# A change to a kernel

A Trainium2 kernel in raw Bass. Each change is traced through the code before it is run; then its result is given, and at the end why.

## The inputs

From the reference program:

~~~python
D_MODEL = 1024
BATCH = 1
SEQ = 1024
DEPTH = 1
FFN_HIDDEN = 2816
H_A = 4
DK_A = 128
DV_A = 256
CONV_W = 4
CHUNK = 64
H_B = 8
DH_B = 128
SB_BLOCK = 128
PLE_DIM = 256
LN_EPS = 1e-5
DEEPNORM_ALPHA = (2 * DEPTH) ** 0.25
DEEPNORM_BETA = (8 * DEPTH) ** -0.25
A_QK_W = 2 * H_A * DK_A
A_V_W = H_A * DV_A
A_O_W = H_A * DV_A
B_QKV_W = 3 * H_B * DH_B
GATE_W = 2 * D_MODEL
SPLIT_IDX = list(np.cumsum([A_QK_W, A_V_W, A_O_W, H_A, H_A, B_QKV_W]))
N_IN = A_QK_W + A_V_W + A_O_W + 2 * H_A + B_QKV_W + GATE_W
kernel_name = "hybrid_mlstm_stickbreaking_macaron_deepnorm"
_drawn_inputs = setup_inputs
def setup_inputs(seed: int = 0) -> dict:
    key = jax.random.key(seed)
    ks = jax.random.split(key, 20)
    f32 = jnp.float32
    def dense(k, shape, fan_in, scale=1.0):
        return jax.random.normal(k, shape, f32) * (scale * fan_in ** -0.5)
    x = jax.random.normal(ks[0], (BATCH, SEQ, D_MODEL), f32)
    p = jax.random.normal(ks[1], (DEPTH, BATCH, SEQ, PLE_DIM), f32)
    ln_g = 1.0 + 0.02 * jax.random.normal(ks[2], (DEPTH, 4, D_MODEL), f32)
    ln_b = 0.02 * jax.random.normal(ks[3], (DEPTH, 4, D_MODEL), f32)
    ffn_wg = dense(ks[4], (DEPTH, 2, D_MODEL, FFN_HIDDEN), D_MODEL)
    ffn_wu = dense(ks[5], (DEPTH, 2, D_MODEL, FFN_HIDDEN), D_MODEL)
    ffn_wd = dense(ks[6], (DEPTH, 2, FFN_HIDDEN, D_MODEL), FFN_HIDDEN, DEEPNORM_BETA)
    w_in = dense(ks[7], (DEPTH, D_MODEL, N_IN), D_MODEL)
    b_in = 0.01 * jax.random.normal(ks[8], (DEPTH, N_IN), f32)
    b_forget = jnp.linspace(3.0, 6.0, H_A, dtype=f32)[None, :] + 0.1 * jax.random.normal(ks[9], (DEPTH, H_A), f32)
    conv_w = dense(ks[10], (DEPTH, CONV_W, A_QK_W), CONV_W)
    conv_b = 0.01 * jax.random.normal(ks[11], (DEPTH, A_QK_W), f32)
    mh_norm_g = 1.0 + 0.02 * jax.random.normal(ks[12], (DEPTH, H_A, DV_A), f32)
    w_branch_a = dense(ks[13], (DEPTH, A_V_W, D_MODEL), A_V_W)
    w_branch_b = dense(ks[14], (DEPTH, H_B * DH_B, D_MODEL), H_B * DH_B)
    w_mix_out = dense(ks[15], (DEPTH, D_MODEL, D_MODEL), D_MODEL, DEEPNORM_BETA)
    w_ple = dense(ks[16], (DEPTH, PLE_DIM, D_MODEL), PLE_DIM, DEEPNORM_BETA)
    w_ple_gate = dense(ks[17], (DEPTH, D_MODEL, D_MODEL), D_MODEL)
    b_ple_gate = 0.01 * jax.random.normal(ks[18], (DEPTH, D_MODEL), f32)
    return {"x": x, "p": p, "ln_g": ln_g, "ln_b": ln_b, "ffn_wg": ffn_wg, "ffn_wu": ffn_wu,
            "ffn_wd": ffn_wd, "w_in": w_in, "b_in": b_in, "b_forget": b_forget, "conv_w": conv_w,
            "conv_b": conv_b, "mh_norm_g": mh_norm_g, "w_branch_a": w_branch_a,
            "w_branch_b": w_branch_b, "w_mix_out": w_mix_out, "w_ple": w_ple,
            "w_ple_gate": w_ple_gate, "b_ple_gate": b_ple_gate}
def setup_inputs(seed=0):
    import zlib
    import numpy as np
    out = dict(_drawn_inputs(seed))
    spreads = {}
    factors = {'b_in': 6.098, 'conv_b': 8.0, 'mh_norm_g': 31.255, 'b_ple_gate': 57.248}
    for name, (base, spread) in spreads.items():
        noise = np.random.default_rng([zlib.crc32(name.encode()), seed]).standard_normal(out[name].shape)
        drawn = base * np.exp(spread * noise) if base else spread * noise
        out[name] = __import__('jax').numpy.asarray(drawn.astype(out[name].dtype))
    for name, factor in factors.items():
        out[name] = (out[name] * factor).astype(out[name].dtype)
    return out
~~~

## The kernel

This version passes the check below. Parts that the changes do not touch are left out, as marked.

~~~python
import concourse.bass as bass
from concourse import mybir
from contextlib import ExitStack
F32 = mybir.dt.float32
F32R = mybir.dt.float32r
ACT = mybir.ActivationFunctionType
ALU = mybir.AluOpType
P = 128
D = 1024
T = 1024
KC = D // P
TT = T // P
PC = 1024
FFN_F = 2816
FC = FFN_F // P
FI = FC // 2
H_A, DK_A, DV_A, CONV_W = 4, 128, 256, 4
H_B, DH_B = 8, 128
NAT = 3072
NG = NAT // 512
NQA = 2 * H_A
NTC = 32
TC_Q, TC_K, TC_GA, TC_GB = 0, 8, 16, 24
NTA = 2 * H_B
# ... lines 25 to 31 stand in the diff
B_QA = B_IF + 1
B_TA = B_QA + NQA
B_TB = B_TA + NTA
B_BR = B_TB + NTC - NTA
B_MIX = B_BR + 2 * 2 * KC
B_FFN2 = B_MIX + KC
B_PLE = B_FFN2 + 6 * FI
N_PIECES = B_PLE + KC
# ... lines 40 to 46 left out
    return out
MU = triangle_units(False)
# ... lines 49 to 55 stand in the diff
        FP = ctx.enter_context(nc.sbuf_tensor("fp", [P, 16064], F32))
        RP = ctx.enter_context(nc.sbuf_tensor("rp", [P, 37120], F32R))
        PS = [ctx.enter_context(nc.psum_tensor(f"bank{b}", [P, 512], F32)) for b in range(8)]
        made = {}
        def sem(name):
            if name not in made:
                made[name] = ctx.enter_context(nc.semaphore(name))
            return made[name]
        def fv(base, n):
            return FP[:, base:base + n]
        def rv(base, n):
            return RP[:, base:base + n]
        raw = [fv(0, PC), fv(PC, PC)]
# ... lines 69 to 85 left out
        X = FP[:, X0:X0 + 8192].rearrange("p (t n) -> p t n", t=TT)
        G0 = X0 + 8192
        lng_t, lnb_t = fv(G0, D), fv(G0 + D, D)
        T0 = G0 + 2048
        W0 = X0
        XH = RP[:, 0:8192].rearrange("p (k n) -> p k n", k=KC)
        XL = RP[:, 8192:16384].rearrange("p (k n) -> p k n", k=KC)
        R2 = 16384
        R3 = 32768
        TRI = rv(36864, P)
        TRIC = rv(36992, P)
        def seg(base):
            return rv(base, PC), rv(base + PC, PC)
        fseg = [seg(R2 + 2048 * s) for s in range(6)]
        cseg = [seg(R3 + 2048 * s) for s in range(2)]
        raw_in = [sem("raw_in0"), sem("raw_in1")]
        w_hi = sem("w_hi")
        w_split = sem("w_split")
# ... lines 104 to 110 left out
        def hi_piece(act, n0, step, hi):
            act.wait_ge(raw_in[n0 % 2], 16 * (n0 // 2) + 8 * step + 16)
            nc.scalar.copy(hi, raw[n0 % 2]).then_inc(w_hi, 1)
        def lo_piece(pool, n0, step, hi, lo):
            pool.wait_ge(w_hi, n0 + step + 1)
            nc.gpsimd.tensor_tensor(lo, raw[n0 % 2], hi, ALU.subtract).then_inc(w_split, 1)
        def three(pe, ps, lh, ll, rh, rl, start, stop, skip=False):
            nc.tensor.matmul(ps, lh, rh, start=start, stop=False, skip_group_check=skip)
            nc.tensor.matmul(ps, lh, rl, start=False, stop=False, skip_group_check=skip)
            return nc.tensor.matmul(ps, ll, rh, start=False, stop=stop, skip_group_check=skip)
        def scale_x(act, tt):
# ... lines 122 to 144 stand in the diff
        prod_t = [fv(T0 + 1024 + 512 * i, 512) for i in range(2)]
        UNITS = [(0, 0), (1, 0), (0, 1), (1, 1)]
        U4 = [0, 4 * FI]
        U16 = [0, 16 * FI]
        def ffn_pool_first(pool, base):
            for n in range(4):
                lo_piece(pool, base + n, 0, *fseg[n])
        def ffn_pool(pool, base):
            with pool.Fori(0, FI - 1) as i:
                for n in range(4, 10):
                    lo_piece(pool, base + n, 6 * i, *fseg[n % 6])
            for n in range(4, 6):
                lo_piece(pool, base + n, 6 * (FI - 1), *fseg[n])
        def ffn_scalar_first(act, base, free):
            for s, v in free:
# ... lines 160 to 166 stand in the diff
                act.wait_ge(sem("f_prod"), U4[r] + 4 * i + u + 1)
                nc.scalar.activation(silu_t[u % 2], PS[2 * (u % 2)][:, :], ACT.Silu)\
                    .then_inc(sem("f_silu"), 1)
                act.wait_ge(sem("f_prod"), U4[r] + 4 * i + u + 3)
                act.wait_ge(sem("f_down_done"), U16[r] + 16 * i + 8 + 8 * h)
                nc.scalar.copy(HH[:, f, h, :], prod_t[u % 2]).then_inc(sem("f_h_hi"), 1)
            def down_weights(i):
# ... lines 174 to 188 stand in the diff
            gate(FI - 1, 2)
            between()
            gate(FI - 1, 3)
        def ffn_tensor(pe, r, base, ready, between_first=None):
            def unit(i, u):
                f, h = UNITS[u]
                if h == 0:
                    pe.wait_ge(w_split, base + 6 * i + 2 * f + 2)
                pe.wait_ge(sem("f_prod"), U4[r] + 4 * i + u + 1)
                for g in range(2):
                    wh, wl = fseg[2 * f + g]
                    for k in range(KC):
                        c = slice(k * P, k * P + P)
                        t = slice(h * 512, h * 512 + 512)
                        last = three(pe, PS[2 * (u % 2) + g][:, :], wh[:, c], wl[:, c],
                                     XH[:, k, t], XL[:, k, t], k == 0, k == KC - 1)
                last.then_inc(sem("f_unit_done"), 1)
            def down(i, h):
                pe.wait_ge(w_split, base + 6 * i + 6)
                pe.wait_ge(sem("f_h_lo"), U4[r] + 4 * i + 2 + 2 * h)
                for o in range(8 * h, 8 * h + 8):
                    tl, dh = o // 2 % 4, o % 2
                    pe.wait_ge(sem("f_down_evac"), U16[r] + 16 * i + o + 1)
                    for f in range(2):
                        t = slice(tl * P, tl * P + P)
                        c = slice(dh * 512, dh * 512 + 512)
                        wh, wl = fseg[4 + f]
                        last = three(pe, PS[4 + o % 4][:, :], HH[:, f, h, t], HL[:, f, h, t],
                                     wh[:, c], wl[:, c], f == 0, f == 1)
                    last.then_inc(sem("f_down_done"), 1)
            for s, v in ready:
                pe.wait_ge(s, v)
# ... lines 221 to 235 stand in the diff
                down(i, 1)
            unit(FI - 1, 0)
            unit(FI - 1, 1)
            unit(FI - 1, 2)
# ... lines 240 to 246 stand in the diff
                nc.vector.tensor_tensor(prod_t[u % 2], silu_t[u % 2], PS[2 * (u % 2) + 1][:, :], ALU.mult)\
                    .then_inc(sem("f_prod"), 1)
                dve.wait_ge(sem("f_h_hi"), U4[r] + 4 * i + u + 1)
                nc.vector.tensor_tensor(HL[:, f, h, :], prod_t[u % 2], HH[:, f, h, :], ALU.subtract)\
                    .then_inc(sem("f_h_lo"), 1)
            def evac(i, o):
                h, tl, dh = o // 8, o // 2 % 4, o % 2
                xs = X[:, 4 * h + tl, dh * 512:dh * 512 + 512]
                dve.wait_ge(sem("f_down_done"), U16[r] + 16 * i + o + 17)
                nc.vector.scalar_tensor_tensor(out=xs, in0=PS[4 + o % 4][:, :], scalar=0.5, in1=xs,
                                               op0=ALU.mult, op1=ALU.add).then_inc(sem("f_down_evac"), 1)
# ... lines 258 to 266 stand in the diff
                    evac(i, o)
            for u in range(3):
                gate(FI - 1, u)
# ... lines 270 to 279 left out
        def ln_loads(act, r, free):
            for s, v in free:
                act.wait_ge(s, v)
            act.dma_start(lng_t, ln_g[r].partition_broadcast(P)).then_inc(sem("ln_gb_in"), 16)
            act.dma_start(lnb_t, ln_b[r].partition_broadcast(P)).then_inc(sem("ln_gb_in"), 16)
# ... lines 285 to 291 left out
        def ln_centre(dve, r, h):
            t4 = slice(4 * h, 4 * h + 4)
            dve.wait_ge(sem("ln_mv"), 8 * r + 4 * h + 4)
            nc.vector.tensor_scalar(ve[:, t4], mv[:, t4, 1], EPS, None, ALU.add).then_inc(sem("ln_ve"), 1)
            dve.wait_ge(sem("ln_gb_in"), 32 * r + 32)
            for tt in range(4 * h, 4 * h + 4):
                nc.vector.scalar_tensor_tensor(out=X[:, tt, :], in0=X[:, tt, :], scalar=mv[:, tt, 0:1], in1=lng_t,
                                               op0=ALU.subtract, op1=ALU.mult).then_inc(sem("ln_ctr"), 1)
                if tt % 4 == 0:
                    dve.wait_ge(sem("ln_sd"), 2 * r + h + 1)
                    nc.vector.reciprocal(rstd[:, t4], ve[:, t4]).then_inc(sem("ln_rstd"), 1)
        def ln_scale(act, r, h):
            t4 = slice(4 * h, 4 * h + 4)
            act.wait_ge(sem("ln_ve"), 2 * r + h + 1)
            nc.scalar.sqrt(ve[:, t4], ve[:, t4]).then_inc(sem("ln_sd"), 1)
            act.wait_ge(sem("ln_rstd"), 2 * r + h + 1)
# ... lines 308 to 315 stand in the diff
            for s, v in free:
                pe.wait_ge(s, v)
            for g in range(8 * h, 8 * h + 8):
                tt, j = g // 2, g % 2
                pe.wait_ge(sem("ln_y"), 8 * r + tt + 1)
                if g % 8 >= 4:
                    pe.wait_ge(sem("ln_tr_lo"), 16 * r + g - 3)
                for k in range(4):
                    last = nc.tensor.transpose(PS[bank + g % 4][:, k * P:k * P + P],
                                               X[:, tt, (4 * j + k) * P:(4 * j + k) * P + P], ident)
                last.then_inc(sem("ln_tr"), 1)
# ... lines 327 to 332 left out
        def t_lo(dve, r, h, bank):
            for g in range(8 * h, 8 * h + 8):
                tt, j = g // 2, g % 2
                k = slice(4 * j, 4 * j + 4)
                dve.wait_ge(sem("ln_tr_hi"), 16 * r + g + 1)
                nc.vector.tensor_tensor(XL[:, k, tt * P:tt * P + P],
                                        PS[bank + g % 4][:, :].rearrange("p (k n) -> p k n", k=4),
                                        XH[:, k, tt * P:tt * P + P], ALU.subtract).then_inc(sem("ln_tr_lo"), 1)
        def nseg(kh):
            b = R2 + 4096 * kh
            return (RP[:, b:b + 2048].rearrange("p (k n) -> p k n", k=4),
# ... lines 344 to 358 stand in the diff
            for s in range(4):
                hi_piece(act, B_NAT + s, 0, npiece(s, 0))
        def nat_tensor(pe, between):
            def group(i, kh, tts):
                wh, wl = nseg(kh)
                for tt in tts:
                    if kh == 0:
                        pe.wait_ge(sem("n_evac"), 8 * i + tt + 1)
                    for k in range(4):
                        t = slice(tt * P, tt * P + P)
                        last = three(pe, PS[tt][:, :], XH[:, 4 * kh + k, t], XL[:, 4 * kh + k, t],
# ... lines 370 to 386 left out
        def nat_vector(dve):
# ... lines 388 to 390 left out
            with dve.Fori(0, NG) as i:
                for tt in range(TT):
                    dve.wait_ge(sem("n_done"), 8 * i + tt + 1)
                    dve.wait_ge(sem(f"n_out{tt % 4}"), 32 * i + 16 * (tt // 4) + 16)
                    nc.vector.tensor_tensor(stage4[tt % 4], PS[tt][:, :], bias_nat[:, bass.ts(i, 512)], ALU.add)\
                        .then_inc(sem("n_evac"), 1)
        def nat_scalar(act):
            act.wait_ge(sem("ln_y"), TT)
            act.wait_ge(sem("ln_ctr"), TT)
            act.wait_ge(sem("f_h_lo"), 4 * FI)
            for n in range(4):
# ... lines 402 to 425 stand in the diff
        def if_tensor(pe):
            pe.wait_ge(sem("n_evac"), 8 * NG + 8)
            pe.wait_ge(w_split, B_IF + 1)
            wh, wl = cseg[B_IF % 2]
            for h in range(2):
                for k in range(KC):
                    c, t = slice(k * P, k * P + P), slice(h * 512, h * 512 + 512)
                    last = three(pe, PS[4 + h][:, :], wh[:, c], wl[:, c], XH[:, k, t], XL[:, k, t],
                                 k == 0, k == KC - 1)
            last.then_inc(sem("if_done"), 1)
        def if_scalar(act):
# ... lines 437 to 444 left out
                nc.scalar.activation(f_raw[:, c], PS[4 + h][32:32 + H_A, :], ACT.Identity,
                                     bias=bif_col[32:32 + H_A, :]).then_inc(sem("if_evac"), 1)
# ... lines 447 to 456 stand in the diff
                    pe.wait_ge(sem("st_evac"), o - 3)
                for k in range(2):
                    l, c = slice(tt * P, tt * P + P), slice(dh * 512, dh * 512 + 512)
                    last = three(pe, PS[o % 4][:, :], ph[:, k, l], pl[:, k, l], wh[:, k, c], wl[:, k, c],
                                 k == 0, k == 1)
                last.then_inc(sem("st_done"), 1)
# ... lines 463 to 505 left out
        def gates_tensor(pe):
            pe.wait_ge(sem("g_act"), 4)
            for n, src in enumerate((g_i, g_f)):
                for tt in range(TT):
                    last = nc.tensor.transpose(PS[4][:, 32 * n + 4 * tt:32 * n + 4 * tt + 4],
# ... lines 511 to 516 left out
        def half_chunk(pe, wseg, h, bank):
            wh, wl = wseg
            for k in range(KC):
                c, t = slice(k * P, k * P + P), slice(h * 512, h * 512 + 512)
                last = three(pe, PS[bank][:, :], wh[:, c], wl[:, c], XH[:, k, t], XL[:, k, t], k == 0, k == KC - 1)
# ... lines 522 to 535 left out
        def qa_vector(dve):
# ... lines 537 to 544 left out
            def pair(i):
                for j in range(2):
                    dve.wait_ge(sem("qa_evac0"), 2 * i + j + 3)
                    dve.wait_ge(sem("qa_evac1"), 2 * i + j + 3)
# ... lines 549 to 552 left out
                    for w in range(1, CONV_W):
                        dve.wait_ge(sem("qa_conv"), 8 * i + 4 * j + w + 8)
                        nc.vector.scalar_tensor_tensor(out=conv_t[j], in0=u_pad[j][:, w:w + T],
                                                       scalar=cw_col[:, 2 * i + j, w:w + 1], in1=conv_t[j],
                                                       op0=ALU.mult, op1=ALU.add).then_inc(sem("qa_conv"), 1)
            with dve.Fori(0, NQA // 2 - 1) as i:
                pair(i)
# ... lines 560 to 567 stand in the diff
            with act.Fori(0, NQA // 2) as i:
# ... lines 569 to 596 left out
        VW = DV_A + 2
# ... lines 598 to 608 left out
                sp.wait_ge(sem("ml_split"), 2 * i + 2)
# ... lines 610 to 619 left out
        def load_at(sp, base, step, a, b):
            for n in range(a, b):
# ... lines 622 to 633 stand in the diff
                    nc.gpsimd.tensor_tensor(lo, src, hi, ALU.subtract).then_inc(sem("ml_split"), 1)
                dg = 0
                for u, (h, sb, t0, n, diag) in enumerate(MU):
                    if diag:
                        pool.wait_ge(sem("ml_d"), NMU * i + u + 1 + NMU)
                        apart(pool, "passed_pool")
                        nc.gpsimd.affine_select(out=m_D[u % 2][:, 0:P], in_=m_D[u % 2][:, 0:P],
                                                compare_op=ALU.is_ge, fill=0.0, base=0, pattern=[[1, P]],
# ... lines 642 to 644 left out
        def ml_tensor(pe):
# ... lines 646 to 650 left out
            pe.wait_ge(sem("qa_evac1"), NQA + 2)
            with pe.Fori(0, H_A) as i:
# ... lines 653 to 658 left out
                def fill(n):
                    j, h = n // 2, n % 2
                    pe.wait_ge(w_split, B_TA + 4 * i + j + 1)
                    pe.wait_ge(sem("ta_evac"), 2 * NCA * i + n + 1)
# ... lines 663 to 665 left out
                pe.wait_ge(sem("ml_split"), 2 * i + 4)
                score(0)
                for u, (h, sb, t0, n, diag) in enumerate(MU):
# ... lines 669 to 675 left out
                    for tl in range((t0 - 512 * h) // P, 4):
# ... lines 677 to 679 left out
                        last = three(pe, PS[2 + tl][:, 0:VW], PHt[u % 2][:, t], PLt[u % 2][:, t],
                                     VH[:, sb, :], VL[:, sb, :], sb == 0, sb == 4 * h + tl)
                    last.then_inc(sem("ml_pv"), 1)
        def ml_scalar(act):
            act.wait_ge(sem("g_col"), 2)
            act.wait_ge(sem("qa_conv"), 4 * NQA + 8)
# ... lines 686 to 692 stand in the diff
                act.sem_inc(sem(f"ml_out{tl}"), 16)
            with act.Fori(0, H_A) as i:
# ... lines 695 to 699 left out
                def evac(n):
                    j, h = n // 2, n % 2
                    act.wait_ge(sem("ta_done"), 2 * NCA * i + n + 1 + 2 * NCA)
                    act.wait_ge(sem(f"ta_out{h}"), 16 * NCA * i + 16 * j + 16)
                    apart(act, "passed_act")
                    nc.scalar.activation(ta_stage[h][:, 0:512], PS[6 + h][:, :], ACT.Identity,
                                         bias=bt_col[:, bass.ds(4 * i + j, 1)]).then_inc(sem("ta_evac"), 1)
                    act.wait_ge(sem("ta_evac"), 2 * NCA * i + n + 3)
                    act.dma_start(s_t[4 * i + j][:, 512 * h:512 * h + 512], ta_stage[h][:, 0:512])\
                        .then_inc(sem(f"ta_out{h}"), 16)
                    if h:
                        hi_piece(act, B_TA + 2 + j, 4 * i, cseg[(B_TA + j) % 2][0])
# ... lines 712 to 828 left out
        def at_pool(pool):
# ... lines 830 to 835 left out
            def head(i, more):
                for s in range(STEPS):
                    if s < NAU and AU[s][4]:
                        pool.wait_ge(sem("at_z"), NAU * i + s + 3)
                        apart(pool, "passed_pool")
                        nc.gpsimd.affine_select(out=z_t[s % 4][:, 0:P], in_=z_t[s % 4][:, 0:P],
                                                compare_op=ALU.is_gt, fill=-1e30, base=0, pattern=[[1, P]],
# ... lines 843 to 869 left out
            pe.wait_ge(sem("ta_evac"), 2 * NTA + 2)
# ... lines 871 to 1022 left out
                def evac(n):
                    j, h = n // 2, n % 2
                    dve.wait_ge(sem("tb_done"), 4 * i + n + 1 + 2 * NCB)
                    dve.wait_ge(sem(f"tb_out{h}"), 32 * i + 16 * j + 16)
                    nc.vector.tensor_scalar(tb_stage[h], PS[6 + h][:, :], bt_col[:, bass.ds(2 * i + (NTA + j), 1)], None,
                                            ALU.add).then_inc(sem("tb_evac"), 1)
# ... lines 1029 to 1103 left out
        YH = RP[:, 0:8192].rearrange("p (a k n) -> p a k n", a=2, k=KC)
        YL = RP[:, 8192:16384].rearrange("p (a k n) -> p a k n", a=2, k=KC)
# ... lines 1106 to 1136 left out
        def br_tensor(pe):
            pe.wait_ge(sem("at_yev"), 2 * H_B + 2)
            pe.wait_ge(sem("tb_evac"), 6 * H_B + 2)
            for m in range(2 * KC):
                h, j = m // KC, m % 2
                for a in range(2):
                    wh, wl = cseg[(B_BR + a) % 2]
# ... lines 1144 to 1146 left out
                    for k in range(KC):
# ... lines 1148 to 1150 left out
                        last = three(pe, PS[2 * j + a][:, :], wh[:, c], wl[:, c], YH[:, a, k, :], YL[:, a, k, :],
# ... lines 1152 to 1198 left out
        def full_tensor(pe, q, base, left, right, ready, between):
# ... lines 1200 to 1207 left out
            for k in range(KC):
                pe.wait_ge(w_split, base + k + 1)
                for o in range(8):
                    last = product(o, k)
# ... lines 1212 to 1214 left out
            for o in range(8, 16):
                pe.wait_ge(sem(q + "evac"), o - 7)
                for k in range(KC):
                    last = product(o, k)
# ... lines 1219 to 1231 left out
        def mix_vector(dve):
            for o in range(16):
# ... lines 1234 to 1236 left out
                dve.wait_ge(sem("x_scaled"), TT + tt + 1)
                nc.vector.tensor_tensor(xs, PS[o % 8][:, :], xs, ALU.add).then_inc(sem("mx_evac"), 1)
                if o % 2:
                    ln_stats(dve, 1, tt, sem("mx_evac"), o + 1)
                if o == 7:
                    ln_centre(dve, 1, 0)
# ... lines 1243 to 1249 stand in the diff
        PWL = RP[:, R2 + 8192:R2 + 16384].rearrange("p (k n) -> p k n", k=KC)
        def ple_sigmoid(act, o):
            act.wait_ge(sem("pg_evac"), o + 1)
            nc.scalar.activation(gate_t[o % 4], gate_t[o % 4], ACT.Sigmoid).then_inc(sem("pg_sig"), 1)
        def ple_sync(sp):
            sp.wait_ge(sem("f_h_lo"), 8 * FI)
            for o in range(16):
                if o >= 2:
                    sp.wait_ge(sem("pg_mul"), o - 1)
                sp.dma_start(pl_t[o % 2], s_ple[o // 2 * P:o // 2 * P + P, o % 2 * 512:o % 2 * 512 + 512])\
                    .then_inc(sem(f"pl_in{o % 2}"), 16)
        def ple_evac(dve, o):
            dve.wait_ge(sem("pg_done"), o + 1)
            if o >= 4:
                dve.wait_ge(sem("pg_mul"), o - 3)
            c = slice(o % 2 * 512, o % 2 * 512 + 512)
            nc.vector.tensor_tensor(gate_t[o % 4], PS[o % 8][:, :], bple_t[:, c], ALU.add).then_inc(sem("pg_evac"), 1)
        def ple_add(dve, o):
            tt, dh = o // 2, o % 2
            xs = X[:, tt, dh * 512:dh * 512 + 512]
            dve.wait_ge(sem("pg_sig"), o + 1)
            dve.wait_ge(sem(f"pl_in{o % 2}"), 16 * (o // 2) + 16)
            nc.vector.tensor_tensor(gate_t[o % 4], gate_t[o % 4], pl_t[o % 2], ALU.mult).then_inc(sem("pg_mul"), 1)
            dve.wait_ge(sem("pg_mul"), o + 1)
            dve.wait_ge(sem("x_scaled"), 3 * TT + tt + 1)
            nc.vector.tensor_tensor(xs, gate_t[o % 4], xs, ALU.add).then_inc(sem("pg_add"), 1)
            if dh:
                ln_stats(dve, 3, tt, sem("pg_add"), o + 1)
        @blk.sync
        def _(sp):
# ... lines 1280 to 1288 left out
            with sp.Fori((B_MIX + AHEAD + 1) // 2, N_PIECES // 2) as j:
                load_pair(sp, j)
            sp.wait_ge(w_split, N_PIECES - 2)
# ... lines 1292 to 1304 stand in the diff
            ln_offset(pool, 0, 1)
# ... lines 1306 to 1311 stand in the diff
            br_pool(pool)
            full_pool(pool, B_MIX, XH, XL)
            ln_offset(pool, 1, 0)
            ffn_pool_first(pool, B_FFN2)
            ln_offset(pool, 1, 1)
            ffn_pool(pool, B_FFN2)
            ln_offset(pool, 2, 0)
            for k in range(2):
                lo_piece(pool, B_PLE + k, 0, PWH[:, k, :], PWL[:, k, :])
            ln_offset(pool, 2, 1)
# ... lines 1322 to 1333 stand in the diff
            qa_tensor(pe)
            ml_tensor(pe)
            at_tensor(pe)
            br_tensor(pe)
            full_tensor(pe, "mx_", B_MIX, (MH, ML), (XH, XL), [(sem("br_mlo"), 2 * KC)], lambda: None)
            transpose_half(pe, 1, 0, 0, [(sem("mx_evac"), 12)])
            ffn_tensor(pe, 1, B_FFN2, [(sem("ln_tr_lo"), 16 + 8)], lambda: (
                transpose_half(pe, 1, 1, 4, [(sem("mx_evac"), 16)]), pe.wait_ge(sem("ln_tr_lo"), 2 * 16)))
            transpose_half(pe, 2, 0, 0, [(sem("f_prod"), 8 * FI + 2)])
            full_tensor(pe, "pg_", B_PLE, (XH, XL), (PWH, PWL),
                        [(sem("ln_tr_lo"), 32 + 8), (sem("f_down_evac"), 32 * FI + 4)],
                        lambda: (transpose_half(pe, 2, 1, 0, [(sem("pg_evac"), 4)]),
                                 pe.wait_ge(sem("ln_tr_lo"), 3 * 16)))
# ... lines 1347 to 1368 stand in the diff
            ml_scalar(act)
            at_scalar(act)
# ... lines 1371 to 1374 left out
            ffn_scalar_first(act, B_FFN2, [(sem("mx_done"), 16)])
# ... lines 1376 to 1382 left out
            ln_loads(act, 2, [(sem("ln_y"), 2 * TT), (sem("ln_ctr"), 2 * TT)])
            ffn_scalar(act, 1, B_FFN2, lambda: ln_scale(act, 2, 0))
            act.wait_ge(sem("f_down_done"), 32 * FI + 16)
            full_scalar(act, B_PLE, PWH, (0, 1))
            t_hi(act, 2, 0, 0)
            ln_scale(act, 2, 1)
# ... lines 1389 to 1411 stand in the diff
            ln_centre(dve, 0, 1)
            t_lo(dve, 0, 1, 4)
            nat_vector(dve)
            gates_vector(dve)
            qa_vector(dve)
            ml_vector(dve)
# ... lines 1418 to 1444 stand in the diff
    def columns(w, step=P):
        n = w.shape[1] // step
        return w.reshape(KC, P, n, step).transpose(2, 1, 0, 3).reshape(n, P, KC * step)
    def ffn(l):
        g, u = columns(a["ffn_wg"][0, l]), columns(a["ffn_wu"][0, l])
        d = a["ffn_wd"][0, l].reshape(FC, P, D)
        return np.stack([g[0::2], u[0::2], g[1::2], u[1::2], d[0::2], d[1::2]], axis=1).reshape(6 * FI, P, PC)
# ... lines 1452 to 1461 left out
    nat = np.concatenate([w[:, va], w[:, vb], w[:, oa]], axis=1)
    nat = nat.reshape(4, 2, P, NG, 512).transpose(3, 0, 2, 1, 4).reshape(4 * NG, P, PC)
    tch = np.concatenate([w[:, qb], w[:, kb], w[:, ga], w[:, gb]], axis=1)
# ... lines 1465 to 1475 stand in the diff
        "b_forget": a["b_forget"][0].reshape(H_A, 1),
        "conv_w": a["conv_w"][0].reshape(CONV_W, NQA, P)[:, pair].transpose(2, 1, 0),
        "conv_b": a["conv_b"][0].reshape(NQA, P)[pair].T,
        "mh_g": a["mh_norm_g"][0].reshape(-1),
# ... lines 1480 to 1499 left out
~~~

## The check

Each version is built for the chip and then run in the instruction-level simulator with its race detector on. The run must end, and the outputs must be finite and agree with the reference within bounds. A version can fail by a data race, a semaphore race, a deadlock, NaN or inf, wrong values, a read of memory that it has not written, or a refusal by the build. The simulator fills memory that was never written with NaN and refuses most reads of bytes that still belong to an earlier tile.

## Change 1, to the kernel above

~~~diff
--- before.py
+++ after.py
@@ -25,7 +25,7 @@
 V_A, V_B, O_A = 0, 1024, 2048
 EPS = 1e-5
 ALPHA = 2.0 ** 0.25
-B_FFN1 = KC
+B_FFN1 = 0
 B_NAT = B_FFN1 + 6 * FI
 B_PLE0 = B_NAT + 4 * NG
 B_IF = B_PLE0 + 4
@@ -49,7 +49,7 @@
 NMU = len(MU)
 AU = triangle_units(True)
 NAU = len(AU)
-def build(nc, w_all, x_nat, b_t, b_if, b_qa, b_nat, b_forget, conv_w, conv_b, mh_g, ln_g, ln_b, b_ple, out,
+def build(nc, w_all, x_t, x_nat, b_t, b_if, b_qa, b_nat, b_forget, conv_w, conv_b, mh_g, ln_g, ln_b, b_ple, out,
           s_ple, s_x, s_nat, s_qa, s_t, s_m, s_h, s_ya, s_yb):
     ctx = ExitStack()
     with ctx:
@@ -122,23 +122,35 @@
             nc.scalar.mul(X[:, tt, :], X[:, tt, :], ALPHA).then_inc(sem("x_scaled"), 1)
         def start_pool(pool):
             nc.gpsimd.memset(ident, 0.0).then_inc(sem("const"), 1)
-            nc.gpsimd.memset(fv(T0, P), 1.0).then_inc(sem("const"), 1)
+            nc.gpsimd.memset(fv(G0, P), 1.0).then_inc(sem("const"), 1)
             pool.wait_ge(sem("const"), 2)
             nc.gpsimd.affine_select(out=ident, in_=ident, compare_op=ALU.not_equal, fill=1.0, base=0,
                                     pattern=[[-1, P]], channel_multiplier=1).then_inc(sem("const"), 1)
-            nc.gpsimd.affine_select(out=TRI, in_=fv(T0, P), compare_op=ALU.is_ge, fill=0.0, base=0,
+            nc.gpsimd.affine_select(out=TRI, in_=fv(G0, P), compare_op=ALU.is_ge, fill=0.0, base=0,
                                     pattern=[[-1, P]], channel_multiplier=1).then_inc(sem("const"), 1)
-            nc.gpsimd.affine_select(out=TRIC, in_=fv(T0, P), compare_op=ALU.is_gt, fill=0.0, base=0,
+            nc.gpsimd.affine_select(out=TRIC, in_=fv(G0, P), compare_op=ALU.is_gt, fill=0.0, base=0,
                                     pattern=[[1, P]], channel_multiplier=-1).then_inc(sem("const"), 1)
-            for n in range(KC):
-                lo_piece(pool, n, 0, XH[:, n, :], XL[:, n, :])
         def start_scalar(act):
-            for n in range(KC):
-                hi_piece(act, n, 0, XH[:, n, :])
-            act.dma_start(X, x_nat).then_inc(sem("x_in"), 16)
+            for j in range(4):
+                act.dma_start(X[:, 2 * j:2 * j + 2, :], x_t[2 * j:2 * j + 2].rearrange("k p n -> p k n"))\
+                    .then_inc(sem(f"xt_in{j}"), 16)
+            for n in range(2):
+                hi_piece(act, B_FFN1 + n, 0, fseg[n][0])
+            for k in range(KC):
+                act.wait_ge(sem(f"xt_in{k // 2}"), 16)
+                nc.scalar.copy(XH[:, k, :], X[:, k, :]).then_inc(sem("xt_hi"), 1)
+                if k in (3, 5):
+                    n = (k + 1) // 2
+                    hi_piece(act, B_FFN1 + n, 0, fseg[n][0])
             for dst, src in ((bt_col, b_t), (bif_col, b_if), (bqa_col, b_qa), (cw_col, conv_w), (cb_col, conv_b),
                              (bf_col[0:H_A, :], b_forget)):
                 act.dma_start(dst, src).then_inc(sem("small_in"), 16)
+            act.wait_ge(sem("xt_lo"), KC)
+            act.dma_start(X, x_nat).then_inc(sem("x_in"), 16)
+        def start_vector(dve):
+            for k in range(KC):
+                dve.wait_ge(sem("xt_hi"), k + 1)
+                nc.vector.tensor_tensor(XL[:, k, :], X[:, k, :], XH[:, k, :], ALU.subtract).then_inc(sem("xt_lo"), 1)
         HH = RP[:, R2 + 12288:R2 + 14336].rearrange("p (f h n) -> p f h n", f=2, h=2)
         HL = RP[:, R2 + 14336:R2 + 16384].rearrange("p (f h n) -> p f h n", f=2, h=2)
         silu_t = [fv(T0 + 512 * i, 512) for i in range(2)]
@@ -160,7 +172,7 @@
                 act.wait_ge(s, v)
             for n in range(4):
                 hi_piece(act, base + n, 0, fseg[n][0])
-        def ffn_scalar(act, r, base, between):
+        def ffn_scalar(act, r, base, between, beside_first=None):
             def gate(i, u):
                 f, h = UNITS[u]
                 act.wait_ge(sem("f_unit_done"), U4[r] + 4 * i + u + 5)
@@ -174,15 +186,20 @@
                 act.wait_ge(sem("f_down_done"), U16[r] + 16 * i + 16)
                 for n in (4, 5):
                     hi_piece(act, base + n, 6 * i, fseg[n][0])
-            with act.Fori(0, FI - 1) as i:
+            def round_(i, beside):
                 gate(i, 0)
                 gate(i, 1)
                 down_weights(i)
                 gate(i, 2)
                 gate(i, 3)
                 for n in range(6, 10):
+                    beside(n - 6)
                     act.wait_ge(sem("f_unit_done"), U4[r] + 4 * i + 7 + (n - 6) // 2)
                     hi_piece(act, base + n, 6 * i, fseg[n - 6][0])
+            if beside_first:
+                round_(0, beside_first)
+            with act.Fori(1 if beside_first else 0, FI - 1) as i:
+                round_(i, lambda n: None)
             gate(FI - 1, 0)
             gate(FI - 1, 1)
             down_weights(FI - 1)
@@ -221,15 +238,27 @@
             if r == 0:
                 pe.sem_inc(sem("f_unit_done"), 4)
                 pe.sem_inc(sem("f_down_done"), 16)
-            if between_first:
+            if r == 0:
+                pe.wait_ge(w_split, base + 2)
+                for k in range(KC):
+                    pe.wait_ge(sem("xt_lo"), k + 1)
+                    for h in range(2):
+                        for g in range(2):
+                            wh, wl = fseg[g]
+                            c, t = slice(k * P, k * P + P), slice(h * 512, h * 512 + 512)
+                            last = three(pe, PS[2 * h + g][:, :], wh[:, c], wl[:, c], XH[:, k, t], XL[:, k, t],
+                                         k == 0, k == KC - 1)
+                        if k == KC - 1:
+                            last.then_inc(sem("f_unit_done"), 1)
+            else:
                 unit(0, 0)
                 unit(0, 1)
                 between_first()
-                unit(0, 2)
-                unit(0, 3)
-                down(0, 0)
-                down(0, 1)
-            with pe.Fori(1 if between_first else 0, FI - 1) as i:
+            unit(0, 2)
+            unit(0, 3)
+            down(0, 0)
+            down(0, 1)
+            with pe.Fori(1, FI - 1) as i:
                 for u in range(4):
                     unit(i, u)
                 down(i, 0)
@@ -240,7 +269,7 @@
             down(FI - 1, 0)
             unit(FI - 1, 3)
             down(FI - 1, 1)
-        def ffn_vector(dve, r, x_ready, evac_hook, half_hook):
+        def ffn_vector(dve, r, evac_hook, half_hook):
             def gate(i, u):
                 f, h = UNITS[u]
                 dve.wait_ge(sem("f_silu"), U4[r] + 4 * i + u + 1)
@@ -258,9 +287,13 @@
             if r == 0:
                 dve.sem_inc(sem("f_prod"), 2)
                 dve.sem_inc(sem("f_down_evac"), 4)
-            for s, v in x_ready:
-                dve.wait_ge(s, v)
-            with dve.Fori(0, FI - 1) as i:
+            for u in range(4):
+                gate(0, u)
+            for o in range(16):
+                if o % 2 == 0:
+                    dve.wait_ge(sem("x_scaled"), 2 * TT * r + o // 2 + 1)
+                evac(0, o)
+            with dve.Fori(1, FI - 1) as i:
                 for u in range(4):
                     gate(i, u)
                 for o in range(16):
@@ -308,8 +341,8 @@
             for tt in range(4 * h, 4 * h + 4):
                 act.wait_ge(sem("ln_ctr"), 8 * r + tt + 1)
                 nc.scalar.mul(X[:, tt, :], X[:, tt, :], rstd[:, tt:tt + 1]).then_inc(sem("ln_n"), 1)
-        def ln_offset(pool, r, h):
-            for tt in range(4 * h, 4 * h + 4):
+        def ln_offset(pool, r, h, step=1):
+            for tt in range(4 * h, 4 * h + 4, step):
                 pool.wait_ge(sem("ln_n"), 8 * r + tt + 1)
                 nc.gpsimd.tensor_tensor(X[:, tt, :], X[:, tt, :], lnb_t, ALU.add).then_inc(sem("ln_y"), 1)
         def transpose_half(pe, r, h, bank, free):
@@ -344,15 +377,20 @@
                     RP[:, b + 2048:b + 4096].rearrange("p (k n) -> p k n", k=4))
         def npiece(s, part):
             return nseg(s // 2)[part][:, 2 * (s % 2):2 * (s % 2) + 2, :].rearrange("p k n -> p (k n)")
+        p_seg, wp_seg = ([rv(R2 + 8192 + 4096 * a + 2048 * b, 2048) for b in range(2)] for a in range(2))
         bias_nat = fv(G0, NAT)
         stage4 = [fv(14016 + 512 * i, 512) for i in range(4)]
+        def ple_piece(n):
+            return [v[:, PC * (n % 2):PC * (n % 2) + PC] for v in (p_seg, wp_seg)[n // 2]]
         def nat_pool_first(pool):
             for s in range(4):
                 lo_piece(pool, B_NAT + s, 0, npiece(s, 0), npiece(s, 1))
         def nat_pool(pool):
-            with pool.Fori(0, NG) as i:
+            with pool.Fori(0, NG - 1) as i:
                 for s in range(4):
                     lo_piece(pool, B_NAT + 4 + s, 4 * i, npiece(s, 0), npiece(s, 1))
+            for n in range(4):
+                lo_piece(pool, B_PLE0 + n, 0, *ple_piece(n))
         def nat_scalar_first(act, free):
             for s, v in free:
                 act.wait_ge(s, v)
@@ -402,24 +440,32 @@
                 act.sem_inc(sem(f"n_out{n}"), 16)
             act.dma_start(bias_nat, b_nat.partition_broadcast(P)).then_inc(sem("bnat_in"), 16)
             act.dma_start(s_x, X).then_inc(sem("x_out"), 16)
+            def store(i, tt, gated):
+                act.wait_ge(sem("n_evac"), 8 * i + tt + 9)
+                if gated:
+                    nc.scalar.activation(stage4[tt % 4], stage4[tt % 4], ACT.Sigmoid).then_inc(sem("n_sig"), 1)
+                    act.wait_ge(sem("n_sig"), 8 * i + tt + 1 - 8 * (O_A // 512))
+                act.dma_start(s_nat[tt * P:tt * P + P, bass.ts(i, 512)], stage4[tt % 4])\
+                    .then_inc(sem(f"n_out{tt % 4}"), 16)
             def round_(i, gated):
                 for s in (0, 1):
                     act.wait_ge(sem("n_half"), i + 1)
                     hi_piece(act, B_NAT + 4 + s, 4 * i, npiece(s, 0))
                 for tt in range(TT):
-                    act.wait_ge(sem("n_evac"), 8 * i + tt + 9)
-                    if gated:
-                        nc.scalar.activation(stage4[tt % 4], stage4[tt % 4], ACT.Sigmoid).then_inc(sem("n_sig"), 1)
-                        act.wait_ge(sem("n_sig"), 8 * i + tt + 1 - 8 * (O_A // 512))
-                    act.dma_start(s_nat[tt * P:tt * P + P, bass.ts(i, 512)], stage4[tt % 4])\
-                        .then_inc(sem(f"n_out{tt % 4}"), 16)
+                    store(i, tt, gated)
                 for s in (2, 3):
                     act.wait_ge(sem("n_done"), 8 * i + 8)
                     hi_piece(act, B_NAT + 4 + s, 4 * i, npiece(s, 0))
             with act.Fori(0, O_A // 512) as i:
                 round_(i, False)
-            with act.Fori(O_A // 512, NG) as i:
+            with act.Fori(O_A // 512, NG - 1) as i:
                 round_(i, True)
+            for n in range(4):
+                hi_piece(act, B_PLE0 + n, 0, ple_piece(n)[0])
+            for n in (B_IF, B_QA):
+                hi_piece(act, n, 0, cseg[n % 2][0])
+            for tt in range(TT):
+                store(NG - 1, tt, True)
         GR = W0
         g_i, g_f, g_t, g_u, g_F = (FP[0:H_A, GR + 1024 * n:GR + 1024 * n + 1024] for n in range(5))
         f_raw = FP[32:32 + H_A, GR + 2048:GR + 3072]
@@ -447,10 +493,7 @@
             act.wait_ge(sem("if_evac"), 4)
             act.dma_start(g_f, f_raw).then_inc(sem("g_in"), 16)
         def ple0_tensor(pe):
-            ph, pl = nseg(0)
-            wh, wl = nseg(1)
-            ph, pl, wh, wl = (v.rearrange("p k n -> p (k n)").rearrange("p (k n) -> p k n", k=2)
-                              for v in (ph, pl, wh, wl))
+            ph, pl, wh, wl = (v.rearrange("p (k n) -> p k n", k=2) for v in (*p_seg, *wp_seg))
             for o in range(16):
                 tt, dh = o // 2, o % 2
                 if o >= 4:
@@ -560,8 +603,6 @@
             gates_columns(dve)
             pair(NQA // 2 - 1)
         def qa_scalar(act):
-            act.sem_inc(sem("qa_evac0"), 2)
-            act.sem_inc(sem("qa_evac1"), 2)
             act.sem_inc(sem("qa_silu"), 2)
             act.sem_inc(sem("qa_out0"), 16)
             act.sem_inc(sem("qa_out1"), 16)
@@ -622,12 +663,13 @@
                 s = (base + AHEAD + n) % 2
                 sp.wait_ge(w_split, base + AHEAD + step + n - 1)
                 sp.dma_start(raw[s], w_all[base + AHEAD + step + n]).then_inc(raw_in[s], 16)
-        def ml_pool(pool):
+        def ml_ones(pool):
             pool.wait_ge(sem("st_done"), 16)
-            pool.sem_inc(sem("ml_split"), 2)
             nc.gpsimd.memset(VL[:, :, DV_A:VW].bitcast(F32), 0.0).then_inc(sem("ml_one"), 1)
             nc.gpsimd.memset(VH[:, :, DV_A + 1:VW].bitcast(F32), 0.0).then_inc(sem("ml_one"), 1)
             nc.gpsimd.memset(VH[:, :, DV_A:DV_A + 1].bitcast(F32), 1.0).then_inc(sem("ml_one"), 1)
+        def ml_pool(pool):
+            pool.sem_inc(sem("ml_split"), 2)
             with pool.Fori(0, H_A) as i:
                 for n, (src, hi, lo) in enumerate([(m_q, QH, QL), (m_k, KH, KL)]):
                     pool.wait_ge(sem("ml_hi"), 3 * i + n + 1)
@@ -686,7 +728,6 @@
             for j in range(2):
                 act.wait_ge(sem(f"qa_out{j}"), 8 * NQA + 16)
             act.sem_inc(sem("ml_d"), NMU)
-            act.sem_inc(sem("ta_evac"), 2)
             for j in range(2):
                 act.sem_inc(sem(f"ta_out{j}"), 16)
             for tl in range(4):
@@ -1243,7 +1284,7 @@
             t_lo(dve, 1, 0, 0)
             ln_centre(dve, 1, 1)
             t_lo(dve, 1, 1, 4)
-        bple_t = fv(G0, D)
+        bple_t = raw[1]
         gate_t = [fv(T0 + 512 * j, 512) for j in range(4)]
         pl_t = [fv(T0 + 2048 + 512 * j, 512) for j in range(2)]
         PWH = RP[:, R2:R2 + 8192].rearrange("p (k n) -> p k n", k=KC)
@@ -1292,13 +1333,19 @@
             sp.dma_start(raw[0], w_all[N_PIECES - 1]).then_inc(raw_in[0], 16)
             ple_sync(sp)
             for tt in range(TT):
-                sp.wait_ge(sem("ln_y"), 3 * TT + tt + 1)
+                if tt in (5, 7):
+                    sp.wait_ge(sem("ln_y_v"), (tt - 3) // 2)
+                else:
+                    sp.wait_ge(sem("ln_y"), 3 * TT + min(tt + 1, 4 + (tt - 2) // 2))
                 sp.dma_start(out[tt * P:tt * P + P, :], X[:, tt, :]).then_inc(sem("out"), 16)
             sp.wait_ge(sem("out"), 16 * TT)
         @blk.gpsimd
         def _(pool):
+            for n in range(2):
+                lo_piece(pool, B_FFN1 + n, 0, *fseg[n])
             start_pool(pool)
-            ffn_pool_first(pool, B_FFN1)
+            for n in range(2, 4):
+                lo_piece(pool, B_FFN1 + n, 0, *fseg[n])
             ffn_pool(pool, B_FFN1)
             ln_offset(pool, 0, 0)
             nat_pool_first(pool)
@@ -1306,6 +1353,7 @@
             nat_pool(pool)
             for n in (B_IF, B_QA, B_QA + 1):
                 lo_piece(pool, n, 0, *cseg[n % 2])
+            ml_ones(pool)
             chunk_pool(pool, B_QA + 2, NQA)
             ml_pool(pool)
             at_pool(pool)
@@ -1322,12 +1370,11 @@
             for k in range(2, KC):
                 lo_piece(pool, B_PLE + k, 0, PWH[:, k, :], PWL[:, k, :])
             ln_offset(pool, 3, 0)
-            ln_offset(pool, 3, 1)
+            ln_offset(pool, 3, 1, 2)
         @blk.tensor
         def _(pe):
-            pe.wait_ge(sem("const"), 5)
-            ffn_tensor(pe, 0, B_FFN1, [(w_split, B_FFN1)])
-            transpose_half(pe, 0, 0, 0, [(sem("f_prod"), 4 * FI + 2)])
+            ffn_tensor(pe, 0, B_FFN1, [])
+            transpose_half(pe, 0, 0, 0, [(sem("const"), 5), (sem("f_prod"), 4 * FI + 2)])
             nat_tensor(pe, lambda: transpose_half(pe, 0, 1, 4, [(sem("f_down_evac"), 16 * FI + 4)]))
             if_tensor(pe)
             ple0_tensor(pe)
@@ -1347,22 +1394,23 @@
         @blk.scalar
         def _(act):
             start_scalar(act)
-            ffn_scalar_first(act, B_FFN1, [])
             ln_loads(act, 0, [(sem("const"), 5)])
-            act.wait_ge(sem("x_in"), 16)
-            for tt in range(TT):
-                scale_x(act, tt)
-            ffn_scalar(act, 0, B_FFN1, lambda: ln_scale(act, 0, 0))
+            def two_tiles(n):
+                act.wait_ge(sem("x_in"), 16)
+                scale_x(act, 2 * n)
+                scale_x(act, 2 * n + 1)
+            ffn_scalar(act, 0, B_FFN1, lambda: ln_scale(act, 0, 0), two_tiles)
             nat_scalar_first(act, [(sem("f_unit_done"), 4 * FI + 4)])
             t_hi(act, 0, 0, 0)
             ln_scale(act, 0, 1)
             t_hi(act, 0, 1, 4)
             nat_scalar(act)
-            for n in (B_IF, B_QA):
-                hi_piece(act, n, 0, cseg[n % 2][0])
             if_scalar(act)
             hi_piece(act, B_QA + 1, 0, cseg[(B_QA + 1) % 2][0])
             ple0_scalar(act)
+            act.sem_inc(sem("qa_evac0"), 2)
+            act.sem_inc(sem("qa_evac1"), 2)
+            act.sem_inc(sem("ta_evac"), 2)
             gates_scalar(act)
             qa_scalar(act)
             nc.scalar.preload_act_table_set("natural_log_exp_and_others")
@@ -1389,23 +1437,23 @@
             full_scalar(act, B_PLE, PWH, range(2, KC))
             for tt in range(4):
                 scale_x(act, tt)
-            act.wait_ge(sem("ln_y"), 3 * TT)
-            act.wait_ge(sem("ln_ctr"), 3 * TT)
+            act.wait_ge(w_split, N_PIECES - 1)
             act.dma_start(bple_t, b_ple.partition_broadcast(P)).then_inc(sem("bple_in"), 16)
-            for o in range(8):
-                ple_sigmoid(act, o)
+            ln_loads(act, 3, [(sem("ln_y"), 3 * TT), (sem("ln_ctr"), 3 * TT)])
             t_hi(act, 2, 1, 0)
             for tt in range(4, TT):
                 scale_x(act, tt)
+            for o in range(8):
+                ple_sigmoid(act, o)
+            ln_scale(act, 3, 0)
             for o in range(8, 16):
                 ple_sigmoid(act, o)
-            ln_loads(act, 3, [(sem("pg_evac"), 16)])
-            ln_scale(act, 3, 0)
             ln_scale(act, 3, 1)
         @blk.vector
         def _(dve):
             dve.sem_inc(sem("n_evac"), 8)
-            ffn_vector(dve, 0, [(sem("x_scaled"), TT)],
+            start_vector(dve)
+            ffn_vector(dve, 0,
                        lambda tt, v: ln_stats(dve, 0, tt, sem("f_down_evac"), v),
                        lambda h: ln_centre(dve, 0, 0) if h == 0 else None)
             t_lo(dve, 0, 0, 0)
@@ -1418,27 +1466,30 @@
             at_vector(dve)
             br_vector(dve)
             mix_vector(dve)
-            ffn_vector(dve, 1, [(sem("x_scaled"), 3 * TT)],
+            ffn_vector(dve, 1,
                        lambda tt, v: ln_stats(dve, 2, tt, sem("f_down_evac"), v),
                        lambda h: ln_centre(dve, 2, 0) if h == 0 else None)
             t_lo(dve, 2, 0, 0)
             ln_centre(dve, 2, 1)
             dve.wait_ge(sem("bple_in"), 16)
-            ple_evac(dve, 0)
-            ple_evac(dve, 1)
+            for o in range(4):
+                ple_evac(dve, o)
+            t_lo(dve, 2, 1, 0)
             for o in range(8):
-                if o + 2 < 8:
-                    ple_evac(dve, o + 2)
                 ple_add(dve, o)
-            t_lo(dve, 2, 1, 0)
+                if o + 4 < 8:
+                    ple_evac(dve, o + 4)
+            ln_centre(dve, 3, 0)
             ple_evac(dve, 8)
             ple_evac(dve, 9)
             for o in range(8, 16):
                 if o + 2 < 16:
                     ple_evac(dve, o + 2)
                 ple_add(dve, o)
-            ln_centre(dve, 3, 0)
             ln_centre(dve, 3, 1)
+            for tt in (5, 7):
+                dve.wait_ge(sem("ln_n"), 3 * TT + tt + 1)
+                nc.vector.tensor_tensor(X[:, tt, :], X[:, tt, :], lnb_t, ALU.add).then_inc(sem("ln_y_v"), 1)
 def lay_out(i):
     import numpy as np
     a = {k: np.asarray(v) for k, v in i.items()}
@@ -1465,11 +1516,12 @@
     btc = np.concatenate([b[qb], b[kb], b[ga], b[gb]])
     branches = np.stack([columns(a["w_branch_a"][0]), columns(a["w_branch_b"][0])], axis=1).reshape(2 * KC, P, PC)
     w_all = np.concatenate([
-        a["x"][0].T.reshape(KC, P, T), ffn(0), nat, a["p"][0, 0].T.reshape(2, P, T),
+        ffn(0), nat, a["p"][0, 0].T.reshape(2, P, T),
         a["w_ple"][0].reshape(2, P, D), columns(wif), columns(w[:, qa])[pair], columns(tch), branches, branches,
         a["w_mix_out"][0].reshape(KC, P, D), ffn(1), a["w_ple_gate"][0].reshape(KC, P, D)])
     return {
         "w_all": w_all,
+        "x_t": a["x"][0].T.reshape(KC, P, T),
         "x_nat": a["x"][0].reshape(TT, P, D).transpose(1, 0, 2),
         "b_t": btc.reshape(NTC, P).T, "b_if": bif, "b_qa": b[qa].reshape(NQA, P)[pair].T,
         "b_nat": np.concatenate([b[va], b[vb], b[oa]]),
~~~

### Trace

1. The diff, hunk by hunk.
- `B_FFN1 = 0`: every piece index falls by 8.
- `x_t` becomes a new argument.
- `start_pool` scratch moves from T0 to G0. Pieces for x are dropped; x.T now loads into X through `xt_in0..3`, with `xt_hi` and `xt_lo` for XH/XL.
- `ffn_scalar` gets a peeled round 0 with `beside`.
- `ffn_tensor` r == 0 gets a k-outer opening on banks 0..3 and fseg[0..1].
- `ffn_vector` peels round 0 and waits `x_scaled` per tile.
- `ln_offset` gets a step; `ln_y_v` is new on Vector.
- `p_seg`/`wp_seg` at R2+8192.. replace `nseg` for the PLE product; the last nat round is changed.
- `qa_evac`, `ta_evac` and `ml_split` primings and the `ml_ones` memsets move.
- `bple_t` becomes raw[1]; `ln_loads(3)` comes earlier; the PLE order on Vector changes.
- Sync, the engine bodies and the host layout follow.

2. Piece numbers. FI = 11, so B_NAT = 66, B_PLE0 = 90, B_IF = 94, B_QA = 95, B_TA = 103, B_TB = 119, B_BR = 135, B_MIX = 167, B_FFN2 = 175, B_PLE = 241, N_PIECES = 249. All shift by 8, an even number, so raw and cseg parity is kept. The host drops the same 8 pieces from `w_all`. This closes.

3. X during the start. The x.T quarters land in X, Scalar copies to XH after `xt_in{k//2}`, and Vector subtracts after `xt_hi` k+1. Does the x_nat load overwrite X too early? `act.wait_ge(sem("xt_lo"), KC)` stands before it, and `xt_lo` 8 implies `xt_hi` 8. Closed.

4. Scratch at G0. X ends at X0+8192 = G0, so the memset there does not touch x.T. `ln_loads(act, 0, [(sem("const"), 5)])` waits for all five const increments before overwriting G0. Closed.

5. Start pieces. Scalar makes hi 0 and 1, then hi 2 after k = 3 and hi 3 after k = 5. GpSimd makes lo 0 and 1, runs `start_pool`, then makes lo 2 and 3, which bring `w_split` to 3 and 4. The order of pieces is kept and nothing blocks: const needs no other engine.

6. The new opening on the tensor engine, run by hand. It waits `w_split` ≥ 2. For each k it waits `xt_lo` k+1, then for h = 0, 1 and g = 0, 1 it multiplies `fseg[g]` with XH/XL at half h into `PS[2 * h + g]`. At k = 7 it increments `f_unit_done` after each h. Banks 0/1 therefore hold gate/up of f = 0, h = 0, and banks 2/3 hold gate/up of f = 0, h = 1. Each bank is its own accumulation group, so interleaving over k is sound.

7. Which unit do the consumers take banks 2/3 for? `UNITS = [(0, 0), (1, 0), (0, 1), (1, 1)]` with `f, h = UNITS[u]` gives u = 1 as f = 1, h = 0. In `unit(0, 1)` banks 2/3 would use `fseg[2 * f + g]` = fseg[2], fseg[3] on the first token half. Could the table mean h first? `down(i, 0)` waits `f_h_lo` ≥ 4i+2, which needs both f of h = 0 after two units. `hi_piece` for n = 6, 7 waits `f_unit_done` 4i+7, three units, since f = 0 is last used at u = 2. So f varies fastest, and the opening's second unit is the wrong one.

8. Consequence for values. Scalar `gate(0, 1)` takes silu of bank 2, and Vector multiplies by bank 3. The result goes to `HH[:, 1, 0, :]` and `HL[:, 1, 0, :]`, where f = 1 of the first half is expected. It contains f = 0 of the second half. `unit(0, 2)` then recomputes f = 0, h = 1 properly. `down(0, 0)` multiplies the wrong hidden block by d1 for token tiles 0..3. One of 22 hidden chunks is wrong for 512 tokens, which is finite but wrong.

9. Consequence for waits. Normally `unit(0, 1)`, with h == 0 and f = 1, waits `w_split` ≥ base+4. The opening replaces it and waits only base+2. Then come `unit(0, 2)` and `unit(0, 3)`, both with h = 1, so `if h == 0` skips the wait. `unit(0, 3)` has f = 1 and reads fseg[2] and fseg[3], hi and lo. Is some other chain ordering GpSimd's lo 2 and lo 3 before it?

10. Chain of `unit(0, 3)`: it waits `f_prod` ≥ 4, that is 2 primed plus gates 0 and 1. Vector gate 1 waits `f_silu` 2. Scalar made hi 2 and hi 3 before that silu, so the hi halves are ordered. For the lo halves, Scalar's earlier waits include `raw_in` for piece 3, `xt_lo`, and const 5. Piece 3's load needs only that piece 1 was released from raw[1]. Const 5 is incremented before `for n in range(2, 4)` on GpSimd. No edge comes from lo 2 or lo 3.

11. Later edges come too late. `down_weights(0)` needs pieces 4 and 5, whose loads need lo 2 and lo 3, but Scalar reaches it only after gate 1, and `unit(0, 3)` does not wait for anything after gate 1. `down(0, 0)` waits `w_split` ≥ 6, but is issued after `unit(0, 3)`. GpSimd's writes of `fseg[2][1]` and `fseg[3][1]` are therefore unordered with the tensor engine's reads. The Trainium skill's overview page says that engines run in parallel and synchronise only through semaphores, so there is no other order to rely on.

12. Remaining places, briefly. Scalar's peeled round 0 scales tiles 2n and 2n+1 for n = 0..3. Vector's `evac(0, o)` waits `x_scaled` 16r + o//2 + 1, matching 8 scalings for r = 0 and 24 in all for r = 1. Does the scaling wait on something that needs evac? Its waits include `x_in` and `f_unit_done` up to 8, from the first four units. Vector gates 0..3 precede evac, so there is no cycle.

13. `bple_t` in raw[1]: the last odd piece is 247, and `act.wait_ge(w_split, N_PIECES - 1)` = 248 covers its release. Piece 248 goes to raw[0]. Closed.

14. The final offset: GpSimd takes tiles 0..3, 4 and 6, Vector 5 and 7. Sync waits `ln_y` 25..28 for tiles 0..3, 29 for tile 4 and 30 for tile 6, with `ln_y_v` 1 and 2 for 5 and 7. The counts agree.

15. Ranking. The missing `w_split` 4 before `unit(0, 3)` is met in the first FFN round and is unordered on every schedule, even when GpSimd happens to be finished in time. The misplaced unit is also certain, but it shows only when outputs are compared. The race detector should report fseg[2]/fseg[3] lo first; wrong values are the alternative if it judges by time only.

Verdict before the run: it fails with a data race (chance of passing: 3 in 100).

### Result

The version failed with a data race.

~~~text
RaceCondition: Single-core race (core 0)
READ(rp) without proper synchronization with prior op WRITE(rp) which is Pool instruction #13, but this READ is only synchronized with Pool instructions through #12.
Prior Instruction I-467 :  PL TensorTensor wait:S[w_hi]>=3 out=[dt.float32r@rp_set+21504:[[37120, 128], [1, 1024]]] in=[dt.float32@fp_set:[[16064, 128], [1, 1024]], dt.float32r@rp_set+20480:[[37120, 128], [1, 1024]]] op=AluOpType.subtract  update:S[w_split]++1
Current Instruction I-1211 :  PE Matmult out=[dt.float32@bank2_set:[[512, 128], [1, 512]]] in=[dt.float32r@rp_set+512:[[37120, 128], [1, 512]], dt.float32r@rp_set+21504:[[37120, 128], [1, 128]]] start_tensor_calc=False stop_tensor_calc=False tile_size=(128, 128) tile_position=(0, 0) 
~~~

## Trying a fix

Steps 9 to 11 hold the race: I-1211, `unit(0, 3)` into bank2, reads `fseg[2]` lo at 21504, written by I-467, Pool #13. Step 7 holds the companion slip. The opening needs f-major units in r 0, including both gates; `down` then needs three finished units.

~~~diff
--- before.py
+++ after.py
@@ -156,5 +156,5 @@
         silu_t = [fv(T0 + 512 * i, 512) for i in range(2)]
         prod_t = [fv(T0 + 1024 + 512 * i, 512) for i in range(2)]
-        UNITS = [(0, 0), (1, 0), (0, 1), (1, 1)]
+        UNITS = [[(0, 0), (0, 1), (1, 0), (1, 1)], [(0, 0), (1, 0), (0, 1), (1, 1)]]
         U4 = [0, 4 * FI]
         U16 = [0, 16 * FI]
@@ -175,5 +175,5 @@
         def ffn_scalar(act, r, base, between, beside_first=None):
             def gate(i, u):
-                f, h = UNITS[u]
+                f, h = UNITS[r][u]
                 act.wait_ge(sem("f_unit_done"), U4[r] + 4 * i + u + 5)
                 act.wait_ge(sem("f_prod"), U4[r] + 4 * i + u + 1)
@@ -209,5 +209,5 @@
         def ffn_tensor(pe, r, base, ready, between_first=None):
             def unit(i, u):
-                f, h = UNITS[u]
+                f, h = UNITS[r][u]
                 if h == 0:
                     pe.wait_ge(w_split, base + 6 * i + 2 * f + 2)
@@ -223,5 +223,5 @@
             def down(i, h):
                 pe.wait_ge(w_split, base + 6 * i + 6)
-                pe.wait_ge(sem("f_h_lo"), U4[r] + 4 * i + 2 + 2 * h)
+                pe.wait_ge(sem("f_h_lo"), U4[r] + 4 * i + 3 + h)
                 for o in range(8 * h, 8 * h + 8):
                     tl, dh = o // 2 % 4, o % 2
@@ -272,5 +272,5 @@
         def ffn_vector(dve, r, evac_hook, half_hook):
             def gate(i, u):
-                f, h = UNITS[u]
+                f, h = UNITS[r][u]
                 dve.wait_ge(sem("f_silu"), U4[r] + 4 * i + u + 1)
                 nc.vector.tensor_tensor(prod_t[u % 2], silu_t[u % 2], PS[2 * (u % 2) + 1][:, :], ALU.mult)\
~~~

`unit(0, 2)` becomes f 1, h 0 and waits `w_split` base+4 before either unit reads pieces 2 and 3; the gates now place the opening's products correctly. The second FFN keeps its order, since its second token half arrives after `between_first`. `down(i, 0)` waits for three units, which also holds in the last round, where it follows unit 2. The main risk is a fault hidden elsewhere, such as the moved `ml_ones` memsets. Chance of passing: 82 in 100.

The patched version failed with a data race.

~~~text
RaceCondition: Single-core race (core 0)
WRITE(fp) without proper synchronization with prior op READ(fp) which is DVE instruction #1793, but this WRITE is only synchronized with DVE instructions through #1792.
Prior Instruction I-10531 : DVE TensorTensor wait:S[x_scaled]>=25 out=[dt.float32@fp_set+2688:[[16064, 128], [1, 512]]] in=[dt.float32@fp_set+12928:[[16064, 128], [1, 512]], dt.float32@fp_set+2688:[[16064, 128], [1, 512]]] op=AluOpType.add  update:S[pg_add]++1
Current Instruction I-10534 : DVE TensorTensor wait:S[pg_mul]>=1 out=[dt.float32@fp_set+12928:[[16064, 128], [1, 512]]] in=[dt.float32@bank4_set:[[512, 128], [1, 512]], dt.float32@fp_set+1024:[[16064, 128], [1, 512]]] op=AluOpType.add  update:S[pg_evac]++1
~~~

### A second try, on top of the first

The first fault is gone, and a second one that it hid now shows. I-10531 is the add of `ple_add(dve, 0)`: DVE #1793 reads `gate_t[0]` at 12928. I-10534 is `ple_evac(dve, 4)`, which writes the same slot from bank4 and waits only for `pg_mul` 1. That count is reached by the multiply before the add, hence ordering through #1792 only. The change sets it off by issuing `ple_evac(dve, o + 4)` directly after `ple_add(dve, o)`. With the old distance of two, the next add's `pg_mul` wait covered this read. The odd tiles likely get cover from `ln_stats`, which is given `pg_add`; even ones have none. The repair has to make reuse of the slot wait for its last reader, `pg_add` o - 3, in `ple_evac`, which covers every call and keeps the new order.

~~~diff
--- before.py
+++ after.py
@@ -1303,5 +1303,5 @@
             dve.wait_ge(sem("pg_done"), o + 1)
             if o >= 4:
-                dve.wait_ge(sem("pg_mul"), o - 3)
+                dve.wait_ge(sem("pg_add"), o - 3)
             c = slice(o % 2 * 512, o % 2 * 512 + 512)
             nc.vector.tensor_tensor(gate_t[o % 4], PS[o % 8][:, :], bple_t[:, c], ALU.add).then_inc(sem("pg_evac"), 1)
~~~

The add that last reads slot o % 4 is number o - 4, and its completion makes `pg_add` o - 3. It also follows the multiply, so nothing that the old wait ordered is lost. In both loops and at pieces 8 and 9 that add is issued before the evacuation, so no cycle arises. What remains is a fault later in the tail, where `ln_centre(dve, 3, 0)` and the split final offset moved; their printed counts agree. Chance of passing: 87 in 100.

The patched version passed the check.

Both message pairs are gone and the values agree; nothing was run on a chip. The patch cures both faults and keeps the early opening. `down(i, 0)` of the second FFN now waits for a third unit where two suffice, giving up slack there. The unit reordering and the changed `down` wait were never tested apart. The cover by `ln_stats` was a guess at left-out lines, and the "odd tiles" there are the odd values of `o`, the second half of each tile. The "pieces 8 and 9" are evacuations `ple_evac(dve, 8)` and `ple_evac(dve, 9)`.

## Why change 1 failed

First fault: the tensor engine must wait for `w_split` 4 before it reads `fseg[2]` and `fseg[3]`. In `unit` that wait stands under `if h == 0:`. Before the change, the f = 1 unit with h = 0 always came ahead of the f = 1 unit with h = 1 and waited for both.

Second fault: a `gate_t` slot may be rewritten only after its last reader, the add in `ple_add`, is known to be finished. The check does not take Vector's program order as proof of that. Before the change, evacuation o + 4 came after `ple_add(dve, o + 1)`, whose wait for its own multiply followed the add of o in the queue.

On a chip the first fault would do harm: the overview page says engines synchronise only through semaphores, so the matmul could read lo halves not yet written. The misplaced unit would spoil values even with lucky timing (not run by itself). For the second fault the runs show only the check's refusal.

The trace in hindsight. The forecast was right, and steps 9 to 11 decided it. Step 5 is false in "const needs no other engine": GpSimd now issues `start_pool` behind `lo_piece` 0 and 1, which wait for Scalar's `w_hi` 1 and 2. No cycle follows, because Scalar makes those two before its const wait. The claims about piece loads in steps 10 and 11 rest partly on the left-out load loop; the message settles that no chain covers lo 2. The misplaced unit of steps 7 and 8 follows from `UNITS`. No run compared values with it in place, and in the patched version the table for the first FFN matches the opening. The trace lists the new PLE order on Vector in step 1 but never traces the reuse of `gate_t`, where the second race lay.

To carry over. When an inlined opening replaces calls of a helper that waits only under a condition such as `if h == 0:`, check which later calls relied on the skipped wait, and that each bank still holds the unit its consumer's table names. When calls that share a buffer slot are reordered, check that some wait ahead of the rewrite still covers the slot's last reader, whether it counts that reader or something ordered after it.
